# A change to a kernel

A Trainium2 kernel in raw Bass. Each change is traced through the code before it is run; then its result is given, and at the end why.

## The inputs

From the reference program:

~~~python
D_MODEL = 1024
BATCH = 1
SEQ = 256
DEPTH = 1
POOL_GROUPS = 4
POOL_WINDOWS = (2, 4, 8, 16)
POOL_GROUP_W = 128
POOL_W = POOL_GROUPS * POOL_GROUP_W
POOL_OUT_GROUP_W = D_MODEL // POOL_GROUPS
ATTN_HEADS = 16
HEAD_DIM = 64
ATTN_W = ATTN_HEADS * HEAD_DIM
Q_BLOCK = 128
N_BRANCH = 2
IN_W = POOL_W + 3 * ATTN_W + ATTN_HEADS + N_BRANCH * D_MODEL
PEER_HEADS = 8
N_KEYS = 128
N_EXPERTS = N_KEYS * N_KEYS
PEER_HALF = 128
PEER_KEY_DIM = 2 * PEER_HALF
PEER_TOPK = 16
TOK_CHUNK = 128
N_MOD = 6
EPS = 1e-6
NEG_INF = -1e30
DEPTH_2 = 2
N_A_LAYERS = DEPTH_2 // 2
N_B_LAYERS = DEPTH_2 - N_A_LAYERS
D_FF = 2816
RWKV_HEAD = 64
RWKV_HEADS = D_MODEL // RWKV_HEAD
LORA_DECAY = 64
LORA_AAA = 64
LORA_GATE = 160
RWKV_LN_EPS = 64e-5
N_SHIFT_MIX = 6
DIFF_HEAD = 64
DIFF_HEADS = D_MODEL // (2 * DIFF_HEAD)
DIFF_V_HEAD = 2 * DIFF_HEAD
NORM_EPS = 1e-6
SUBLN_EPS = 1e-5
_drawn_inputs = setup_inputs
def setup_inputs(seed=0):
    out = dict(first_inputs(seed))
    for name, value in second_inputs(seed + 1).items():
        if name != "x":
            out[name + "_2"] = value
    return out
def setup_inputs(seed=0):
    import zlib
    import numpy as np
    out = dict(_drawn_inputs(seed))
    spreads = {}
    factors = {'norm1_g': 3.675,
     'pool_scale': 4.824,
     'norm2_g': 8.656,
     'ffn_norm_2': 3.25,
     'mix_norm_2': 4.357,
     'rwkv_w1_2': 7.176,
     'rwkv_w2_2': 6.918,
     'rwkv_a0_2': 4.648,
     'rwkv_k_k_2': 64.0,
     'rwkv_k_a_2': 8.0,
     'rwkv_ln_g_2': 64.0,
     'rwkv_ln_b_2': 64.0,
     'kv_norm_2': 44.414,
     'k_norm_2': 52.389,
     'diff_q_norm_2': 64.0,
     'diff_subln_2': 64.0,
     'diff_lambda_2': 3.587}
    for name, (base, spread) in spreads.items():
        noise = np.random.default_rng([zlib.crc32(name.encode()), seed]).standard_normal(out[name].shape)
        drawn = base * np.exp(spread * noise) if base else spread * noise
        out[name] = __import__('jax').numpy.asarray(drawn.astype(out[name].dtype))
    for name, factor in factors.items():
        out[name] = (out[name] * factor).astype(out[name].dtype)
    return out
~~~

## The kernel

This version passes the check below. Parts that the changes do not touch are left out, as marked.

~~~python
import math
from contextlib import ExitStack
import concourse.bass as bass
from concourse import mybir
F32 = mybir.dt.float32
F32R = mybir.dt.float32r
U32 = mybir.dt.uint32
I32 = mybir.dt.int32
ALU = mybir.AluOpType
ACT = mybir.ActivationFunctionType
AXX = mybir.AxisListType.X
P = 128
D = 1024
T = 256
KT = D // P
TT = T // P
WRING = 3
SLOTW = 2048
CW = SLOTW // KT
EPS = 1e-6
NEG = -1e30
HEADS, DH = 16, 64
# ... lines 23 to 38 left out
def projection_number(n):
    return n - 33 * sum(n >= BASE[f"ffn{f}"] + 33 for f in range(4))
# ... lines 41 to 49 left out
        self.engine, self.done, self.count = engine, done, 0
# ... lines 51 to 56 left out
def build_program(nc, A, out):
    ctx = ExitStack()
    with ctx:
# ... lines 60 to 62 left out
        def S(name):
            if name not in sems:
                sems[name] = ctx.enter_context(nc.semaphore(name))
            return sems[name]
        w_raw = [sb(f"w_raw{i}", [P, SLOTW]) for i in range(WRING)]
        w_hi = [sb(f"w_hi{i}", [P, SLOTW], F32R) for i in range(WRING)]
        w_lo = [sb(f"w_lo{i}", [P, SLOTW], F32R) for i in range(WRING)]
        x = sb("x", [P, TT, D])
# ... lines 71 to 74 left out
        act_lo = sb("act_lo", [P, 512], F32R)
        big = sb("big", [P, 8 * SLOTW])
        aux = sb("aux", [P, 6400])
        ident = sb("ident", [P, P])
        ones = sb("ones", [P, T])
        amask = sb("amask", [P, 384])
        wkv_masks = sb("wkv_masks", [P, 5, P])
        head_pick = sb("head_pick", [P, KT // 2, HEADS // 2])
        head_rows = sb("head_rows", [HEADS // 2, D // 2])
# ... lines 84 to 88 left out
        w_f = sb("w_f", [P, KT, HEADS])
        bank = [ctx.enter_context(nc.psum_tensor(f"bank{i}", [P, 512], F32)) for i in range(8)]
        def bigs(i, count=1):
            return big[:, i * SLOTW:(i + count) * SLOTW]
        def fm(flat):
            return flat.rearrange("p (k t) -> p k t", t=T)
        def tm(flat):
            return flat.rearrange("p (a d) -> p a d", a=TT)
        def col(name, k):
            return vec[:, COL[name] + k:COL[name] + k + 1]
        squares, norm_row = tm(bigs(7)), big[:, 7 * SLOTW:7 * SLOTW + T]
# ... lines 100 to 102 left out
        silu_g = big[:, 6 * SLOTW:6 * SLOTW + 512]
        act_f = big[:, 6 * SLOTW + 512:6 * SLOTW + 1024]
# ... lines 105 to 107 left out
        h2tok = aux[:, 2 * D:4 * D].rearrange("p (a d) -> p a d", a=TT)
        MOD_SLOTS, MOD_FRONT, MOD_W = 24, 8, 2 * D
        MOD_DVE = {step: i + 1 for i, step in enumerate(
            ["c_wide", "rows0", "sh1_sc1", "scale0", "rows1", "gt1_0", "gt1_1", "sh2", "rows2", "gt2_0", "gt2_1", "sc2",
# ... lines 112 to 118 left out
            return j % 5 if j < MOD_FRONT else 4 + j % 2
        def mod_landed(j):
            return 16 * sum(mod_home(i) == mod_home(j) for i in range(j + 1))
        qT, kT, vtok = fm(bigs(0)), fm(bigs(1)), tm(bigs(2))
        upool, ga, gb = bigs(3)[:, 0:4 * T].rearrange("p (g t) -> p g t", t=T), fm(bigs(4)), fm(bigs(5))
        pool_win = bigs(3)[:, 4 * T:8 * T].rearrange("p (a t) -> p a t", t=T)
        w_pool = bigs(6)[:, 0:4 * T].rearrange("p (g d) -> p g d", g=4)
# ... lines 126 to 135 stand in the diff
            for name, count in PHASES:
                if BASE[name] <= n < BASE[name] + count:
                    j = n - BASE[name]
                    break
            def columns(w, c0):
                return w.rearrange("(k p) c -> p k c", p=P)[:, :, c0:c0 + CW]
            if name == "w_in":
# ... lines 143 to 164 left out
        def load_mod(sp, j):
            if MOD_FRONT > j >= 5:
                sp.wait_ge(S("mod_mm"), j - 4)
            elif j == MOD_FRONT:
                sp.wait_ge(S("mod_mm"), 5)
            elif j == MOD_FRONT + 1:
                sp.wait_ge(S("setup_tr"), 2)
            elif j > MOD_FRONT:
# ... lines 173 to 210 left out
        def split_hi(act, n, i, loaded):
# ... lines 212 to 214 left out
            act.activation(w_hi[i][:, :], w_raw[i][:, :], ACT.Copy).then_inc(S("w_hi"), 1)
# ... lines 216 to 249 left out
        def project(pe, n, hi, lo, mode, ready=None):
# ... lines 251 to 254 left out
            if number >= 2:
                pe.wait_ge(S(f"proj_free{number % 2}"), number // 2)
# ... lines 257 to 310 left out
        def norm_pool(pool, n):
# ... lines 312 to 320 left out
            pool.tensor_scalar(stat[:, 2:4].unsqueeze(2), ss, 1.0 / D, EPS, ALU.mult, ALU.add).then_inc(S("norm_ms"), 1)
            pool.wait_ge(S("norm_ms"), n + 1)
            pool.tensor_tensor(stat[:, 4:6], stat[:, 2:4], stat[:, 6:8], ALU.pow).then_inc(S("norm_rstd"), 1)
        def keep_warm(pe, products, b=2):
            for _ in range(products):
                pe.matmul(bank[b][:, 0:T], ident[:, :], ones[:, :], start=True, stop=True)
# ... lines 327 to 366 left out
        def norm_modulate(dve, n):
            dve.wait_ge(S("mod_dve"), MOD_DVE[f"scale{n}"])
# ... lines 369 to 374 left out
        def norm_split(dve, n):
            for half in range(2):
                dve.wait_ge(S("norm_hh"), 4 * SPLIT.index(n) + 2 * half + 2)
                k0 = 4 * half
                dve.tensor_tensor(hl[:, k0:k0 + 4, :], hf[:, k0:k0 + 4, :], hh[:, k0:k0 + 4, :].bitcast(F32),
                                  ALU.subtract).then_inc(S("act_split"), 1)
# ... lines 381 to 445 left out
        def ffn_act(act, f, hi):
# ... lines 447 to 454 left out
            def act_round(i, n):
                act.wait_ge(S("ffn_mult"), i + (FTILES * f + 1))
                act.wait_ge(S("slot_done"), n)
                act.activation(act_hi[:, :], act_f, ACT.Copy).then_inc(S("ffn_act_hi"), 1)
# ... lines 459 to 480 left out
        def ffn_dve(dve, f, lo):
# ... lines 482 to 517 left out
            for tt in range(TT):
                for half in range(2):
                    part = x[:, tt, half * 512:(half + 1) * 512]
                    dve.scalar_tensor_tensor(out=part, in0=bank[4 + 2 * tt + half][:, :], scalar=0.5, in1=part,
                                             op0=ALU.mult, op1=ALU.add).then_inc(S("x_ready"), 1)
# ... lines 523 to 550 left out
        def setup_act(act):
# ... lines 552 to 561 left out
            act.dma_start(w_pool, A["w_pool"][0].rearrange("g c d -> c g d")).then_inc(S("late_params"), 16)
        N_PARAMS, N_LATE = 16 * (7 + 7 + 4 + 1), 16 * 11
        CONSTS = {"ones": 1, "ident": 2, "causal": 4, "token_count": 5}
        pool_order = []
        def setup_pool(pool):
# ... lines 567 to 570 left out
            pool.memset(ones[:, :], 1.0).then_inc(S("consts"), 1)
            o.wait()
            pool.affine_select(out=ident[:, :], in_=ident[:, :], compare_op=ALU.not_equal, fill=1.0, base=0,
                               pattern=[[-1, P]], channel_multiplier=1).then_inc(S("consts"), 1)
            o(pool.memset(amask[:, :], 0.0))
            o.wait()
            for c0 in (0, 256):
                pool.affine_select(out=amask[:, c0:c0 + P], in_=amask[:, c0:c0 + P], compare_op=ALU.is_ge, fill=NEG,
                                   base=0, pattern=[[-1, P]], channel_multiplier=1).then_inc(S("consts"), 1)
            pool.iota(small[:, 80:96], pattern=[[1, 16]], base=1, channel_multiplier=0,
                      allow_small_or_imprecise_dtypes=True).then_inc(S("consts"), 1)
# ... lines 582 to 588 left out
        def mod_turn_pe(pe, b):
            pe.wait_ge(S("mod_dve"), MOD_DVE[f"rows{b}"])
            if b > 0:
                g0 = 2 * b - 2
                if b == 2:
                    pe.wait_ge(S("mod_dve"), MOD_DVE["gt1_1"])
# ... lines 595 to 602 left out
        def setup_pe(pe):
            pe.wait_ge(S("consts"), CONSTS["ident"])
            pe.wait_ge(S("c_loaded"), 16)
            pe.transpose(bank[4][:, 0:KT], c_rows, ident[0:KT, 0:KT]).then_inc(S("setup_tr"), 1)
            pe.wait_ge(S("mod_dve"), MOD_DVE["c_wide"])
            for j in range(MOD_FRONT):
# ... lines 609 to 613 left out
                if j == 6:
                    pe.wait_ge(S("params"), N_PARAMS)
                    pe.transpose(bank[1][:, 0:P], vec_rows[:, 0:P], ident[:, :])
                    pe.transpose(bank[1][:, P:NVEC], vec_rows[0:NVEC_B, P:2 * P], ident[0:NVEC_B, 0:NVEC_B])\
                      .then_inc(S("setup_tr"), 1)
            mod_turn_pe(pe, 0)
        def mod_rows_dve(dve, b):
# ... lines 621 to 626 left out
            dve.tensor_tensor(mod_rows, mod_bank[b][:, :], mod_bias[b], ALU.add).then_inc(S("mod_dve"), 1)
        def mod_columns(dve, b, g0, count, c0):
            dve.wait_ge(S("mod_turn"), MOD_TURN[f"tr{b}"])
            src = (bank[0] if b == 0 else mod_bank[b])[:, :].rearrange("p (j q) -> p j q", q=P)
            dve.tensor_copy(modc[:, c0:c0 + 4 * count].rearrange("p (g j) -> p j g", j=4),
                            src[:, :, 32 * g0:32 * (g0 + count):32]).then_inc(S("mod_dve"), 1)
        def mod_scale(dve, i):
            g = ("norm1_g", "norm2_g")[i]
            dve.wait_ge(S("mod_dve"), MOD_DVE[("sh1_sc1", "sc2")[i]])
            dve.scalar_tensor_tensor(out=modc[:, 32 + KT * i:32 + KT * (i + 1)],
                                     in0=modc[:, 16 * i + KT:16 * i + 2 * KT], scalar=1.0,
                                     in1=vec[:, COL[g]:COL[g] + KT], op0=ALU.add, op1=ALU.mult).then_inc(S("mod_dve"), 1)
        def mod_gates(dve, b):
            for i in range(2):
                dve.wait_ge(S("mod_turn"), MOD_TURN[f"gt{b}_{i}"])
                dve.tensor_copy((gt1 if b == 1 else gt2)[:, i * 512:(i + 1) * 512], bank[4 + i][:, :])\
                   .then_inc(S("mod_dve"), 1)
        def setup_dve(dve, lo):
            o = Order(dve, S("dve_order"))
            dve.wait_ge(S("setup_tr"), 1)
            dve.tensor_copy(c_wide, bank[4][:, 0:KT].unsqueeze(2).to_broadcast([P, KT, 32])).then_inc(S("mod_dve"), 1)
            dve.wait_ge(S("consts"), CONSTS["token_count"])
# ... lines 649 to 663 left out
        WIN = BASE["w_in"]
        Q0, K0, V0, U0, GA0, GB0 = WIN, WIN + 4, WIN + 8, WIN + 12, WIN + 14, WIN + 18
        def block1_pe(pe):
            pe.wait_ge(S("mod_dve"), MOD_DVE["sh1_sc1"])
            keep_warm(pe, 3)
            for n in range(WIN, WIN + 22):
                project(pe, n, hh, hl, "T" if V0 <= n < U0 else "F", fresh_norm(pe, 0) if n == WIN else None)
                if MOD_FRONT + n < MOD_SLOTS:
                    mod_pe(pe, MOD_FRONT + n)
                if n in (9, 17):
                    mod_turn_pe(pe, (n - 1) // 8)
                if n == WIN + 1:
                    pe.wait_ge(S("late_params"), N_LATE)
                    for k in range(KT):
# ... lines 678 to 736 stand in the diff
                    keys_pe(pe)
        def forget_softplus(act):
            o = Order(act, S("act_order"))
            act.wait_ge(S("forget_z"), 1)
            o(act.activation(ftmp, logf, ACT.Abs))
            o.wait()
            o(act.activation(ftmp, ftmp, ACT.Exp, scale=-1.0))
            o.wait()
            act.activation(ftmp, ftmp, ACT.Ln, bias=1.0).then_inc(S("softplus"), 1)
            act.wait_ge(S("consts"), CONSTS["causal"])
            act.activation(mask_r, amask[:, :], ACT.Copy).then_inc(S("att_consts"), 1)
# ... lines 748 to 754 stand in the diff
                b, free = evac_ready(act, n)
                act.activation(qT[:, 2 * j:2 * j + 2, :], b[:, :], ACT.Copy, scale=DH ** -0.5).then_inc(free, 1)
            if n == GA0:
                act.wait_ge(S("mod_mm"), MOD_SLOTS)
            if GA0 <= n:
                b, free = evac_ready(act, n)
                g, j = (ga, n - GA0) if n < GB0 else (gb, n - GB0)
                act.activation(g[:, 2 * j:2 * j + 2, :], b[:, :], ACT.Sigmoid).then_inc(free, 1)
        def block1_act(act, hi):
            hi.upto(0)
            norm_act(act, 0, hi)
            act.wait_ge(S("late_params"), N_LATE)
            for n in range(WIN, WIN + 22):
                hi.upto(n + 2)
                if n == WIN + 3:
                    forget_softplus(act)
# ... lines 771 to 798 stand in the diff
            hi.upto(BASE["w_out"] + 4)
            keys_act(act)
            hi.upto(BASE["w_out"] + 5)
        def forget_sums(dve, o):
            dve.wait_ge(S("forget_logits"), 1)
            dve.tensor_scalar(logf, bank[2][0:HEADS, 0:T], b_f, None, ALU.add).then_inc(S("forget_z"), 1)
            dve.wait_ge(S("softplus"), 1)
            o(dve.tensor_scalar(logf, logf, 0.0, None, ALU.min))
            o.wait()
            o(dve.tensor_tensor(logf, logf, ftmp, ALU.subtract))
            o.wait()
# ... lines 810 to 817 stand in the diff
                two = b[:, :].rearrange("p (a t) -> p a t", a=2)
                if n < V0:
                    v = dve.tensor_copy(kT[:, 2 * (n - K0):2 * (n - K0) + 2, :], two)
                elif n < U0:
                    v = dve.tensor_copy(vtok[:, :, CW * (n - V0):CW * (n - V0 + 1)], two)
                else:
                    v = dve.tensor_copy(upool[:, 2 * (n - U0):2 * (n - U0) + 2, :], two)
                v.then_inc(free, 1)
        def pooled_gate(dve):
            dve.wait_ge(S(f"proj_free{projection_number(GB0 - 1) % 2}"), projection_number(GB0 - 1) // 2 + 1)
            dve.wait_ge(S(f"proj_free{projection_number(GB0 - 2) % 2}"), projection_number(GB0 - 2) // 2 + 1)
            for g in range(4):
                dve.wait_ge(S("pool_out"), g + 1)
                for half in range(2):
                    k = 2 * g + half
                    v = dve.scalar_tensor_tensor(out=ga[:, k, :], in0=bank[4 + g][:, half * T:(half + 1) * T],
                                                 scalar=col("pool_scale", k), in1=ga[:, k, :],
                                                 op0=ALU.mult, op1=ALU.mult)
                v.then_inc(S("pool_mixed"), 1)
        def block1_dve(dve, lo, o):
            for n in range(WIN, WIN + 22):
# ... lines 839 to 844 left out
                if n == 10:
                    mod_gates(dve, 1)
                    mod_columns(dve, 1, 2, 2, 16)
                if n == 18:
                    mod_gates(dve, 2)
                    mod_columns(dve, 2, 0, 2, 24)
# ... lines 851 to 863 stand in the diff
                dve.wait_ge(S("att_exp"), h + 1)
# ... lines 865 to 885 stand in the diff
            win = big[:, 7 * SLOTW:8 * SLOTW].rearrange("p (b g t) -> p b g t", b=2, g=4)
            src = upool
            for b, free in ((projection_number(U0) % 2, projection_number(U0) // 2 + 1),
                            (projection_number(U0 + 1) % 2, projection_number(U0 + 1) // 2 + 1)):
                dve.wait_ge(S(f"proj_free{b}"), free)
            for level in range(4):
                shift, dst = 1 << level, win[:, level % 2, :, :]
                o(dve.tensor_tensor(dst[:, level:4, shift:T], src[:, level:4, shift:T], src[:, level:4, 0:T - shift],
                                    ALU.add))
# ... lines 895 to 897 left out
            for g, w in enumerate(POOL_WINDOWS):
                s = win[:, g % 2, g, :]
                dve.scalar_tensor_tensor(out=pooled[:, g, 16:T], in0=s[:, 16:T], scalar=1.0 / w, in1=upool[:, g, 16:T],
                                         op0=ALU.mult, op1=ALU.subtract)
                o(dve.tensor_tensor(s[:, 0:16], s[:, 0:16], inv_count[:, g, :], ALU.mult))
            o.wait()
            for g in range(4):
                dve.tensor_tensor(pooled[:, g, 0:16], win[:, g % 2, g, 0:16], upool[:, g, 0:16], ALU.subtract)\
                   .then_inc(S("pooled"), 1)
        res_count = [0]
        def split_rest(dve, values, hi_name, hi_before):
            for half in range(2):
                k = slice(4 * half, 4 * half + 4)
                dve.wait_ge(S(hi_name), hi_before + 2 * half + 2)
                dve.tensor_tensor(hl[:, k, :], values[:, k, :], hh[:, k, :].bitcast(F32), ALU.subtract)\
                   .then_inc(S("act_split"), 1)
        def residual(dve, lo, base, gate_bc=None):
            tmp = big[:, 0:2 * 512].rearrange("p (b a c) -> p b a c", b=2, a=TT)
            for j in range(4):
                lo.upto(base + j + 2)
                b, free = evac_ready(dve, base + j)
                two = b[:, :].rearrange("p (a t) -> p a t", a=TT)
                part = x[:, :, j * CW:(j + 1) * CW]
                if gate_bc is not None:
                    dve.tensor_tensor(tmp[:, j % 2], two, gate_bc[:, j * CW:(j + 1) * CW].unsqueeze(1)
                                      .to_broadcast([P, TT, CW]), ALU.mult).then_inc(free, 1)
                    dve.wait_ge(free, projection_number(base + j) // 2 + 1)
                    dve.tensor_tensor(part, part, tmp[:, j % 2], ALU.add).then_inc(S("x_ready"), 1)
                else:
                    dve.tensor_tensor(part, part, two, ALU.add).then_inc(free, 1)
                    dve.wait_ge(free, projection_number(base + j) // 2 + 1)
                    dve.sem_inc(S("x_ready"), 1)
        QRY = BASE["query"]
        UNITS, NROW = TT * PEER_HEADS, TT * PEER_HEADS * TOPK
        GROUP, LAG = 8, 12
        STEPS = NROW + LAG
        ring_rows = [big[:, s * D:(s + 1) * D] for s in range(RROWS)]
        keys_rows = big[:, 4 * SLOTW:5 * SLOTW].rearrange("p (j c) -> p j c", c=P)
        keysT = big[:, 6 * SLOTW:7 * SLOTW].rearrange("p (j n) -> p j n", n=NKEYS)
        scores_tok = big[:, 4 * SLOTW:6 * SLOTW].rearrange("p (a n) -> p a n", a=TT)
        query = big[:, 7 * SLOTW:7 * SLOTW + 1024].rearrange("p (b i t) -> p b i t", b=2, i=2)
        diag = big[:, 7 * SLOTW + 1024:8 * SLOTW].rearrange("p (s n) -> p s n", n=P)
        v_out = big[:, 6 * SLOTW:7 * SLOTW].rearrange("p (a d) -> p a d", a=TT)
        final_gain = big[:, 5 * SLOTW:5 * SLOTW + D]
# ... lines 942 to 958 left out
        def row_landed(eng, turn):
            eng.wait_ge(S(f"row{turn % RROWS}"), 16 * (turn // RROWS + 1))
        def row_consumed(eng, turn):
            eng.wait_ge(S(f"row_used{turn % RROWS}"), turn // RROWS + 1)
# ... lines 963 to 966 left out
        def keys_pe(pe):
            pe.wait_ge(S("keys"), 16)
# ... lines 969 to 972 left out
        def peer_pe(pe):
# ... lines 974 to 1001 left out
            for i in range(STEPS):
# ... lines 1003 to 1007 left out
                if i >= LAG:
                    r = i - LAG
                    turn, tt = v_turn(r), r // P
# ... lines 1011 to 1016 left out
                    mm.then_inc(S(f"row_used{turn % RROWS}"), 1)
        def keys_act(act):
            for g in range(4):
                act.wait_ge(S("keys_tr"), g + 1)
                act.activation(keysT[:, 4 * g:4 * g + 4, :], bank[4 + g][:, :], ACT.Copy).then_inc(S("keysT"), 1)
        def peer_act(act, hi):
            norm_act(act, 1, hi)
            for tt in range(TT):
                for half in range(2):
                    act.wait_ge(S("h2tok_tr"), 2 * tt + half + 1)
                    act.activation(h2tok[:, tt, half * 512:(half + 1) * 512], bank[4 + 2 * tt + half][:, :], ACT.Copy)\
                       .then_inc(S("h2tok"), 1)
            def query_out(h):
# ... lines 1030 to 1032 left out
                act.activation(query[:, h % 2], b[:, :], ACT.Copy).then_inc(S("query"), 1)
# ... lines 1034 to 1052 left out
            for i in range(STEPS):
# ... lines 1054 to 1071 left out
                if 0 <= r < NROW:
                    turn = v_turn(r)
# ... lines 1074 to 1084 left out
        def peer_pool(pool):
            norm_pool(pool, 1)
            def gather(table, r, turn):
                if turn >= RROWS:
                    row_consumed(pool, turn - RROWS)
                pool.indirect_dma_start(ring_rows[turn % RROWS], None, table,
                                        bass.IndirectOffsetOnAxis(ap=expert[:, r:r + 1], axis=0))\
                    .then_inc(S(f"row{turn % RROWS}"), 16)
# ... lines 1093 to 1109 left out
        def top16(dve, o, values, tops, indices):
            n = range(len(values))
            for b in range(2):
                part = slice(8 * b, 8 * b + 8)
# ... lines 1114 to 1126 left out
        def rank_experts(dve, o, u):
# ... lines 1128 to 1159 left out
            dve.scalar_tensor_tensor(out=expert[:, cols], in0=sel_key[:, 0], scalar=float(NKEYS), in1=sel_key[:, 1],
                                     op0=ALU.mult, op1=ALU.add).then_inc(S("experts"), 1)
# ... lines 1162 to 1165 left out
        def peer_dve(dve, lo, o):
            norm_dve(dve, 1, None)
            def dot_product(r):
                turn = u_turn(r)
                row = ring_rows[turn % RROWS]
                row_landed(dve, turn)
                dve.scalar_tensor_tensor(out=row, in0=row, scalar=1.0, in1=h2tok[:, r // P, :], op0=ALU.mult, op1=ALU.mult,
                                         accum_out=dots[:, r:r + 1]).then_inc(S(f"row_used{turn % RROWS}"), 1)
# ... lines 1174 to 1182 left out
            def add_experts(tt):
                row_consumed(dve, v_turn(tt * P + P - 1))
                for half in range(2):
                    part = slice(half * 512, (half + 1) * 512)
                    o(dve.tensor_tensor(v_out[:, tt, part], bank[4 + 2 * tt + half][:, :], gt2[:, part], ALU.mult))
                o.wait()
                dve.tensor_tensor(x[:, tt, :], x[:, tt, :], v_out[:, tt, :], ALU.add).then_inc(S("peer_x"), 1)
# ... lines 1190 to 1242 left out
        CHUNK, CHUNKS = 64, T // 64
# ... lines 1244 to 1319 left out
        def head_sums_pe(pe, i, squares):
            pe.wait_ge(S("head_squares"), 4 * (i + 1))
            for k in range(KT):
                half, i = k // 4, k % 4
# ... lines 1324 to 1339 left out
        def head_guard_dve(dve, i, scale, guard, op0, op1):
            dve.wait_ge(S("head_sums"), i + 1)
            dve.tensor_scalar(head_rstd, bank[4][0:HEADS // 2, :], scale, guard, op0, op1).then_inc(S("head_ms"), 1)
        def head_scale_dve(dve, i, values, gain):
            for kp in range(4):
                dve.wait_ge(S("head_spread"), 4 * i + kp + 1)
                part = values[:, 2 * kp:2 * kp + 2, :]
# ... lines 1347 to 1349 left out
        def rwkv_pe(pe):
# ... lines 1351 to 1366 left out
            for m in range(3):
                pe.wait_ge(S("lora_act"), m + 1)
                for kp in range(4):
# ... lines 1370 to 1372 left out
                    for k in (2 * kp, 2 * kp + 1):
                        o_ = bank[4 + q % 2][:, (k % 2) * T:(k % 2 + 1) * T]
# ... lines 1375 to 1395 left out
            for kp in range(4):
                for k in (2 * kp, 2 * kp + 1):
                    for g in range(2):
                        ch = slice(g * DH, (g + 1) * DH)
# ... lines 1400 to 1402 left out
            for b in range(2):
                pe.wait_ge(S(f"proj_free{b}"), (projection_number(RKV + 12) + 1 - b) // 2)
            for c in range(CHUNKS):
                for k in range(KT):
                    for g in range(2):
                        ch = slice(g * DH, (g + 1) * DH)
# ... lines 1409 to 1418 left out
            for kp in range(4):
                for k in (2 * kp, 2 * kp + 1):
                    for c in range(CHUNKS):
                        for g in range(2):
                            ch, col0 = slice(g * DH, (g + 1) * DH), (k % 2) * T + c * CHUNK
# ... lines 1424 to 1430 left out
        def wkv_pe(pe):
            for step in WKV:
                what, c, i = step
                tok = slice(c * CHUNK, (c + 1) * CHUNK)
                for g in range(2):
# ... lines 1436 to 1457 left out
                    def product(to, side, *terms):
                        for j in range(4):
                            for t, (lhs, rhs) in enumerate(terms):
                                for half in range(2):
                                    ch = slice(half * DH, (half + 1) * DH)
# ... lines 1463 to 1521 left out
        def wkv_pool(pool):
            for c in range(CHUNKS):
                for g in range(2):
                    m = wkv_matrices(c, g)
                    pool.wait_ge(S("wkv_dt"), 2 * c + g + 1)
                    pool.tensor_tensor(m["T"].rearrange("p (j n) -> p j n", j=4), m["Dt"].rearrange("p (j n) -> p j n", j=4),
                                       ident64.unsqueeze(1).to_broadcast([P, 4, DH]), ALU.add).then_inc(S("wkv_t"), 1)
# ... lines 1529 to 1550 left out
                        v = dve.tensor_tensor(m["T"], m["T"], second, ALU.add)
                    elif (what, i) == ("prep", 3):
                        dve.tensor_tensor(m["T"], m["T"], first, ALU.add)
                        v = dve.tensor_tensor(heads(m["RK"]), heads(second), each(up_incl), ALU.mult)
                    elif (what, i) == ("prep", 4):
                        v = dve.tensor_tensor(m["T"], m["T"], first, ALU.add)
# ... lines 1557 to 1562 left out
                        v = dve.tensor_tensor(heads(m["S"]), heads(chain_dve[:, T:2 * T]), after, ALU.mult)
                    v.then_inc(S("wkv_dve"), 1)
        def rwkv_act(act, hi):
            norm_act(act, 3, hi)
            def mix_hi(i, position):
                act.wait_ge(S("mixed"), position - 1)
                act.wait_ge(S("slot_done"), RKV + 4 * i)
                act.activation(hh[:, :, :], mixed[(position - 1) % 2], ACT.Copy).then_inc(S("mix_hi"), 1)
# ... lines 1571 to 1574 left out
            for j in range(4):
                hi.upto(RKV + j + 2)
                b, free = evac_ready(act, RKV + j)
                act.activation(rT[:, 2 * j:2 * j + 2, :], b[:, :], ACT.Copy).then_inc(free, 1)
# ... lines 1579 to 1581 left out
            act.activation(mid_a, bank[3][LORA:2 * LORA, 0:T], ACT.Copy).then_inc(S("lora_act"), 1)
# ... lines 1583 to 1621 left out
            act.activation(growth, hf[:, :, :], ACT.Exp, scale=DECAY).then_inc(S("decays"), 1)
            act.wait_ge(S("decays"), 1)
            act.activation(carry, carry, ACT.Exp, scale=-DECAY)
            act.activation(hf[:, :, :], hf[:, :, :], ACT.Exp, scale=-DECAY).then_inc(S("decays"), 1)
            act.activation(sig, sig, ACT.Exp, scale=-DECAY).then_inc(S("decays"), 1)
# ... lines 1627 to 1631 left out
            for c in range(CHUNKS):
                act.wait_ge(S("v_turned"), c + 1)
                act.activation(v_tok[:, c, :], bank[c][:, :], ACT.Copy).then_inc(S("v_tok"), 1)
# ... lines 1635 to 1651 left out
        def rwkv_dve(dve, lo, o):
# ... lines 1653 to 1744 left out
            for kp in range(4):
                dve.wait_ge(S("bonus_sum"), kp + 1)
                part = vT[:, 2 * kp:2 * kp + 2, :]
                dve.tensor_tensor(part, part, bank[4 + kp][:, :], ALU.mult).then_inc(S("bonus_v"), 1)
# ... lines 1749 to 1760 left out
            dve.tensor_scalar(y_stat, y_stat, 1.0 / DH, RWKV_EPS, ALU.mult, ALU.add).then_inc(S("y_ms"), 1)
# ... lines 1762 to 1766 left out
            for kp in range(4):
                dve.wait_ge(S("y_affine"), kp + 1)
                part = scratch[:, 2 * kp:2 * kp + 2, :]
                o(dve.tensor_tensor(part, part, vT[:, 2 * kp:2 * kp + 2, :], ALU.add))
                o.wait()
                dve.tensor_tensor(part, part, gate_fm[:, 2 * kp:2 * kp + 2, :], ALU.mult).then_inc(S("mix_scaled"), 1)
# ... lines 1773 to 1780 left out
        def head_out(act, n, values, squares, j):
# ... lines 1782 to 1784 left out
            act.wait_ge(S("head_squares"), (4 if values is k_sh else 8) + j + 1)
# ... lines 1786 to 1844 left out
        def diff_pe(pe):
# ... lines 1846 to 1854 left out
            def scores(h):
                for c in range(2):
                    if h >= 1:
                        pe.wait_ge(S("df_masked"), 2 * h - 1 + c)
                    ch = slice(DH * c, DH * (c + 1))
                    for qt in range(TT):
                        mm = pe.matmul(bank[2 + c][:, key_span(qt)], q_df[ch, h, qt * P:(qt + 1) * P],
                                       k_sh[ch, h, 0:P * (qt + 1)], start=True, stop=True)
                    mm.then_inc(S("df_scores"), 1)
            def turn(h):
                pe.wait_ge(S("df_attn"), h + 1)
                if h >= 2:
                    pe.wait_ge(S("df_pT"), h - 1)
                for j in range(3):
                    mm = pe.transpose(bank[4 + h % 2][:, j * P:(j + 1) * P], df_s[:, h % 3, 0, j * P:(j + 1) * P],
                                      ident[:, :])
                mm.then_inc(S("df_turned"), 1)
            def values(h):
                pe.wait_ge(S("df_pT"), h + 1)
                if h >= 2:
                    pe.wait_ge(S("df_out"), h - 1)
                for qt, j, kt in ((0, 0, 0), (1, 1, 0), (1, 2, 1)):
                    mm = pe.matmul(bank[6 + h % 2][:, qt * P:(qt + 1) * P], df_pT[:, h % 2, j * P:(j + 1) * P],
                                   v_sh[:, kt, h * P:(h + 1) * P], start=(kt == 0), stop=(kt == qt))
                mm.then_inc(S("df_pv"), 1)
# ... lines 1880 to 1895 left out
        def diff_act(act, hi):
# ... lines 1897 to 1900 left out
            act.activation(lam_exp, lam_exp, ACT.Exp).then_inc(S("lam_exp"), 1)
# ... lines 1902 to 1906 left out
            def exps(h):
                for c in range(2):
                    act.wait_ge(S("df_max"), 2 * h + c + 1)
                    for qt in range(TT):
                        s = df_s[:, h % 3, c, key_span(qt)]
                        a = act.activation(s, s, ACT.Exp, bias=df_max[:, h % 3, c, qt:qt + 1],
                                           accum_out=df_sum[:, h % 3, c, qt:qt + 1])
                    a.then_inc(S("df_exp"), 1)
            def copy_out(h):
                act.wait_ge(S("df_turned"), h + 1)
                if h >= 2:
                    act.wait_ge(S("df_pv"), h - 1)
                act.activation(df_pT[:, h % 2, :], bank[4 + h % 2][:, 0:384], ACT.Copy).then_inc(S("df_pT"), 1)
# ... lines 1920 to 1938 left out
            for kp in range(4):
                act.wait_ge(S("mix_scaled"), kp + 5)
                act.activation(hh[:, 2 * kp:2 * kp + 2, :], hf[:, 2 * kp:2 * kp + 2, :], ACT.Copy).then_inc(S("mix_out_hi"), 1)
            hi.upto(BASE["diff_o"] + 5)
        def diff_dve(dve, lo, o):
# ... lines 1944 to 1948 left out
            dve.tensor_reduce(lam_exp, lam_products, AXX, ALU.add).then_inc(S("lam_sums"), 1)
            norm_dve(dve, 7, lambda k: col("mix1", k))
            dve.wait_ge(S("lam_exp"), 1)
            dve.scalar_tensor_tensor(out=lam_row, in0=lam_exp[:, 1:2], scalar=-LAM_INIT, in1=lam_exp[:, 0:1],
                                     op0=ALU.add, op1=ALU.subtract).then_inc(S("lam_row"), 1)
# ... lines 1954 to 2097 left out
~~~

## The check

Each version is built for the chip and then run in the instruction-level simulator with its race detector on. The run must end, and the outputs must be finite and agree with the reference within bounds. A version can fail by a data race, a semaphore race, a deadlock, NaN or inf, wrong values, a read of memory that it has not written, or a refusal by the build. The simulator fills memory that was never written with NaN and refuses most reads of bytes that still belong to an earlier tile.

## Change 1, to the kernel above

~~~diff
--- before.py
+++ after.py
@@ -126,10 +126,11 @@
         pooled = bigs(6)[:, 4 * T:8 * T].rearrange("p (g t) -> p g t", g=4)
         inv_count = small[:, 0:64].rearrange("p (g t) -> p g t", g=4)
         logf, cumf, negf, ftmp = (aux[0:HEADS, 4096 + i * T:4096 + (i + 1) * T] for i in range(4))
-        att_s = big[:, 7 * SLOTW:7 * SLOTW + 4 * 384].rearrange("p (b n) -> p b n", b=4)
-        att_pT = big[:, 6 * SLOTW:6 * SLOTW + 768].rearrange("p (b n) -> p b n", b=2)
+        att_s = big[:, 6 * SLOTW:6 * SLOTW + 6 * 384].rearrange("p (b n) -> p b n", b=6)
+        att_pT = big[:, 6 * SLOTW + 6 * 384:6 * SLOTW + 10 * 384].rearrange("p (b n) -> p b n", b=4)
         mask_r, ident_r = act_hi[:, 0:384], act_hi[:, 384:512]
-        negf_hi, negf_lo = act_lo[0:HEADS, 0:T], act_lo[0:HEADS, T:2 * T]
+        negf_pair, negf_hi, negf_lo = act_lo[0:48, 0:384], act_lo[0:HEADS, 0:384], act_lo[32:48, 0:384]
+        head_choice = act_lo[0:48, 384:400]
         b_f = small[0:HEADS, 64:65]
         att_stat = aux[:, 5120:5120 + 8 * 4].rearrange("p (b n) -> p b n", b=4)
         def slot_source(n):
@@ -678,59 +679,69 @@
                         mm = pe.matmul(bank[2][0:HEADS, 0:T], w_f[:, k, :], hf[:, k, :], start=(k == 0),
                                        stop=(k == KT - 1))
                     mm.then_inc(S("forget_logits"), 1)
-            pe.wait_ge(S("pooled"), 4)
-            pe.wait_ge(S("mod_dve"), MOD_DVE["sc2"])
-            for g in range(4):
-                for half in range(2):
-                    mm = pe.matmul(bank[4 + g][:, half * T:(half + 1) * T], w_pool[:, g, half * P:(half + 1) * P],
-                                   pooled[:, g, :], start=True, stop=True)
-                mm.then_inc(S("pool_out"), 1)
-            pe.wait_ge(S("pool_mixed"), 4)
             pe.wait_ge(S("att_consts"), 4)
             for b in range(2):
                 pe.wait_ge(S(f"proj_free{b}"), projection_number(U0) // 2)
-            def scores(h):
-                po, k = DH * (h % 2), h // 2
-                if h >= 2:
-                    pe.wait_ge(S("att_exp"), h - 1)
+            def scores(p):
+                if p == 1:
+                    for b in range(2):
+                        pe.wait_ge(S(f"proj_free{b}"), projection_number(GB0 + 4) // 2)
+                elif p >= 2:
+                    pe.wait_ge(S("att_exp"), 2 * p - 2)
+                outs = [bank[2 - 2 * (p % 2) + e] for e in range(2)]
+                for e in range(2):
+                    pe.matmul(outs[e][:, 0:384], ident_r, mask_r, start=True, stop=False)
+                    pe.matmul(outs[e][:, 0:384], head_choice[:, 2 * p + e:2 * p + e + 1].to_broadcast([48, P]), negf_pair,
+                              start=False, stop=False)
                 for qt in range(TT):
                     n_keys = P * (qt + 1)
-                    o_ = bank[2 + h % 2][:, P * qt:P * qt + n_keys]
-                    pick = ident_r[0:HEADS, h:h + 1].to_broadcast([HEADS, P])
-                    pe.matmul(o_, qT[po:po + DH, k, qt * P:(qt + 1) * P], kT[po:po + DH, k, 0:n_keys],
-                              start=True, stop=False)
-                    for part in (negf_hi, negf_lo):
-                        pe.matmul(o_, pick, part[:, 0:n_keys], start=False, stop=False)
-                    mm = pe.matmul(o_, ident_r, mask_r[:, P * qt:P * qt + n_keys], start=False, stop=True)
-                mm.then_inc(S("att_scores"), 1)
-            def turn(h):
-                pe.wait_ge(S("att_p"), h + 1)
-                if h >= 2:
-                    pe.wait_ge(S("att_pT"), h - 1)
-                for j in range(3):
-                    mm = pe.transpose(bank[4 + h % 2][:, j * P:(j + 1) * P], att_s[:, h % 4, j * P:(j + 1) * P],
-                                      ident[:, :])
-                mm.then_inc(S("att_turned"), 1)
-            def values(h):
-                po = DH * (h % 2)
-                pe.wait_ge(S("att_pT"), h + 1)
-                if h % 2 == 0 and h >= 4:
-                    pe.wait_ge(S("att_out"), h // 2 - 1)
-                o_ = bank[6 + (h // 2) % 2][po:po + DH, :]
+                    for e in range(2):
+                        ch = slice(DH * e, DH * (e + 1))
+                        mm = pe.matmul(outs[e][:, P * qt:P * qt + n_keys], qT[ch, p, qt * P:(qt + 1) * P],
+                                       kT[ch, p, 0:n_keys], start=False, stop=True)
+                        if qt == TT - 1:
+                            mm.then_inc(S("att_scores"), 1)
+            def pool_product():
+                pe.wait_ge(S("pooled"), 4)
+                pe.wait_ge(S("mod_dve"), MOD_DVE["sc2"])
+                for g in range(4):
+                    for half in range(2):
+                        mm = pe.matmul(bank[4 + g][:, half * T:(half + 1) * T], w_pool[:, g, half * P:(half + 1) * P],
+                                       pooled[:, g, :], start=True, stop=True)
+                    mm.then_inc(S("pool_out"), 1)
+            def turn(p):
+                if p == 0:
+                    pe.wait_ge(S("pool_mixed"), 4)
+                for h in (2 * p, 2 * p + 1):
+                    pe.wait_ge(S("att_p"), h + 1)
+                    if h >= 2:
+                        pe.wait_ge(S("att_pT"), h - 1)
+                    for j in range(3):
+                        mm = pe.transpose(bank[4 + h % 2][:, j * P:(j + 1) * P], att_s[:, h % 6, j * P:(j + 1) * P],
+                                          ident[:, :])
+                    mm.then_inc(S("att_turned"), 1)
+            def values(p):
+                pe.wait_ge(S("att_pT"), 2 * p + 2)
+                if p >= 2:
+                    pe.wait_ge(S("att_out"), p - 1)
                 for qt, j, kt in ((0, 0, 0), (1, 1, 0), (1, 2, 1)):
-                    mm = pe.matmul(o_[:, qt * P:(qt + 1) * P], vtok[:, kt, h * DH:(h + 1) * DH],
-                                   att_pT[:, h % 2, j * P:(j + 1) * P], start=(kt == 0), stop=(kt == qt))
+                    for e in range(2):
+                        h, ch = 2 * p + e, slice(DH * e, DH * (e + 1))
+                        mm = pe.matmul(bank[6 + p % 2][ch, qt * P:(qt + 1) * P], vtok[:, kt, h * DH:(h + 1) * DH],
+                                       att_pT[:, h % 4, j * P:(j + 1) * P], start=(kt == 0), stop=(kt == qt))
                 mm.then_inc(S("att_pv"), 1)
-            for h in range(HEADS + 4):
-                if h < HEADS:
-                    scores(h)
-                if h < 3:
-                    keep_warm(pe, 3, 7)
-                if 3 <= h <= HEADS + 2:
-                    turn(h - 3)
-                if h >= 4:
-                    values(h - 4)
+            PAIRS = HEADS // 2
+            scores(0)
+            pool_product()
+            scores(1)
+            keep_warm(pe, 6, 6)
+            for p in range(2, PAIRS + 2):
+                turn(p - 2)
+                if p < PAIRS:
+                    scores(p)
+                values(p - 2)
             keep_warm(pe, 2)
+            pe.wait_ge(S("att_exp"), HEADS)
             for n in range(BASE["w_out"], BASE["w_out"] + 4):
                 project(pe, n, hh, hl, "T", fresh(pe, "y1_hi", 0, 2, "y1") if n == BASE["w_out"] else None)
                 if n == BASE["w_out"] + 1:
@@ -748,7 +759,9 @@
             act.wait_ge(S("consts"), CONSTS["ident"])
             act.activation(ident_r, ident[:, :], ACT.Copy).then_inc(S("att_consts"), 1)
             act.wait_ge(S("cumf"), 2)
-            act.activation(negf_hi, negf, ACT.Copy).then_inc(S("att_consts"), 1)
+            act.wait_ge(S("negf_base"), 2)
+            act.activation(negf_hi[:, 0:P], negf[:, 0:P], ACT.Copy)
+            act.activation(negf_hi[:, P:384], negf, ACT.Copy).then_inc(S("att_consts"), 1)
         def block1_gate_out(act, n):
             j = n - WIN
             if Q0 <= n < K0:
@@ -771,28 +784,30 @@
                 block1_gate_out(act, n)
             def exps(h):
                 act.wait_ge(S("att_max"), h + 1)
-                if h >= 4:
-                    act.wait_ge(S("att_turned"), h - 3)
+                if h >= 6:
+                    act.wait_ge(S("att_turned"), h - 5)
                 for qt in range(TT):
                     keys = slice(P * qt, P * qt + P * (qt + 1))
-                    a = act.activation(att_s[:, h % 4, keys], bank[2 + h % 2][:, keys], ACT.Exp,
+                    a = act.activation(att_s[:, h % 6, keys], bank[2 - 2 * (h // 2 % 2) + h % 2][:, keys], ACT.Exp,
                                        bias=att_stat[:, h % 4, qt:qt + 1], accum_out=att_stat[:, h % 4, 2 + qt:3 + qt])
                 a.then_inc(S("att_exp"), 1)
             def copy_out(h):
                 act.wait_ge(S("att_turned"), h + 1)
-                if h >= 2:
-                    act.wait_ge(S("att_pv"), h - 1)
-                act.activation(att_pT[:, h % 2, :], bank[4 + h % 2][:, 0:384], ACT.Copy).then_inc(S("att_pT"), 1)
+                if h >= 4:
+                    act.wait_ge(S("att_pv"), h // 2 - 1)
+                act.activation(att_pT[:, h % 4, :], bank[4 + h % 2][:, 0:384], ACT.Copy).then_inc(S("att_pT"), 1)
             def y1_hi(kp):
                 act.wait_ge(S("att_out"), 2 * kp + 2)
                 act.activation(hh[:, 2 * kp:2 * kp + 2, :], hf[:, 2 * kp:2 * kp + 2, :], ACT.Copy).then_inc(S("y1_hi"), 1)
-            for h in range(HEADS + 3):
-                if h < HEADS:
-                    exps(h)
-                if h >= 3:
-                    copy_out(h - 3)
-                if h in (12, 16, 18):
-                    y1_hi((h - 12) // 3)
+            for p in range(HEADS // 2 + 2):
+                if p >= 2:
+                    copy_out(2 * p - 4)
+                    copy_out(2 * p - 3)
+                if p < HEADS // 2:
+                    exps(2 * p)
+                    exps(2 * p + 1)
+                if p in (5, 7, 9):
+                    y1_hi((p - 5) // 2)
             act.wait_ge(S("att_out"), HEADS // 2)
             act.dma_start(keys_rows, A["peer_sub_keys"][0].rearrange("h i n c -> n (h i) c")).then_inc(S("keys"), 16)
             y1_hi(3)
@@ -810,8 +825,14 @@
             dve.tensor_tensor_scan(cumf, ones[0:HEADS, :], logf, 0.0, ALU.mult, ALU.add).then_inc(S("cumf"), 1)
             dve.wait_ge(S("cumf"), 1)
             dve.tensor_scalar(negf, cumf, -1.0, None, ALU.mult).then_inc(S("cumf"), 1)
+            dve.wait_ge(S("consts"), CONSTS["causal"])
+            dve.tensor_scalar(negf_pair, amask[0:48, :], 0.0, None, ALU.mult).then_inc(S("negf_base"), 1)
+            dve.tensor_tensor(head_choice, ident[0:48, 0:HEADS], ident[0:48, 32:32 + HEADS], ALU.add)\
+               .then_inc(S("negf_base"), 1)
             dve.wait_ge(S("att_consts"), 3)
-            dve.tensor_tensor(negf_lo, negf, negf_hi.bitcast(F32), ALU.subtract).then_inc(S("att_consts"), 1)
+            dve.tensor_tensor(negf_lo[:, 0:P], negf[:, 0:P], negf_hi[:, 0:P].bitcast(F32), ALU.subtract)
+            dve.tensor_tensor(negf_lo[:, P:384], negf, negf_hi[:, P:384].bitcast(F32), ALU.subtract)\
+               .then_inc(S("att_consts"), 1)
         def block1_out(dve, n):
             if K0 <= n < GA0:
                 b, free = evac_ready(dve, n)
@@ -851,13 +872,13 @@
                     mod_scale(dve, 1)
                 if n == GA0:
                     pool_windows(dve, o)
-            pooled_gate(dve)
             def row_max(h):
                 dve.wait_ge(S("att_scores"), h + 1)
                 if h >= 4:
                     dve.wait_ge(S("att_p"), h - 3)
                 for qt in range(TT):
-                    v = dve.tensor_reduce(att_stat[:, h % 4, qt:qt + 1], bank[2 + h % 2][:, P * qt:P * qt + P * (qt + 1)],
+                    v = dve.tensor_reduce(att_stat[:, h % 4, qt:qt + 1],
+                                          bank[2 - 2 * (h // 2 % 2) + h % 2][:, P * qt:P * qt + P * (qt + 1)],
                                           AXX, ALU.max, negate=True)
                 v.then_inc(S("att_max"), 1)
             def normalise(h):
@@ -865,21 +886,25 @@
                 o(dve.reciprocal(att_stat[:, h % 4, 4:6], att_stat[:, h % 4, 2:4]))
                 o.wait()
                 for qt in range(TT):
-                    s = att_s[:, h % 4, P * qt:P * qt + P * (qt + 1)]
+                    s = att_s[:, h % 6, P * qt:P * qt + P * (qt + 1)]
                     v = dve.tensor_scalar(s, s, att_stat[:, h % 4, 4 + qt:5 + qt], None, ALU.mult)
                 v.then_inc(S("att_p"), 1)
             def gate(k):
-                dve.wait_ge(S("att_pv"), 2 * k + 2)
+                dve.wait_ge(S("att_pv"), k + 1)
                 dve.tensor_tensor(hf[:, k, :], bank[6 + k % 2][:, 0:T], gb[:, k, :], ALU.mult).then_inc(S("att_gated"), 1)
                 dve.wait_ge(S("att_gated"), k + 1)
                 dve.tensor_tensor(hf[:, k, :], hf[:, k, :], ga[:, k, :], ALU.add).then_inc(S("att_out"), 1)
-            for h in range(HEADS + 6):
-                if h < HEADS:
-                    row_max(h)
-                if 1 <= h <= HEADS:
-                    normalise(h - 1)
-                if h >= 7 and h % 2 == 1:
-                    gate((h - 7) // 2)
+            for p in range(HEADS // 2 + 3):
+                if p < HEADS // 2:
+                    row_max(2 * p)
+                    row_max(2 * p + 1)
+                if p == 0:
+                    pooled_gate(dve)
+                if 1 <= p <= HEADS // 2:
+                    normalise(2 * p - 2)
+                    normalise(2 * p - 1)
+                if p >= 3:
+                    gate(p - 3)
             split_rest(dve, hf, "y1_hi", 0)
             residual(dve, lo, BASE["w_out"], gt1)
         def pool_windows(dve, o):
~~~

### Trace

1. Hunks in order.
- Buffers: `att_s` moves from slot 7 of `big` (4 buffers) to slot 6 (6 buffers). `att_pT` moves to offset 6*SLOTW+2304 (4 buffers). `act_lo` gains `negf_pair` and `head_choice`; `negf_hi` and `negf_lo` stay in it with other slices.
- PE: `scores`, `turn` and `values` work on head pairs. Scores use banks 2,3 (even p) and 0,1 (odd p). The pool product becomes `pool_product()`, called after `scores(0)`. The `pool_mixed` wait moves into `turn(0)`. `keep_warm(pe, 6, 6)` is new, and a wait for `att_exp` 16 precedes `w_out`.
- ACT: `negf_hi` is written in two pieces after a new semaphore `negf_base`. `exps`, `copy_out` and `y1_hi` follow pairs.
- DVE: it writes the `negf_pair` zeros, `head_choice` and `negf_lo`. `pooled_gate` moves after `row_max(0)` and `row_max(1)`. `normalise` and `gate` follow pairs.

2. Layout in slot 6, as float offsets. `w_pool = bigs(6)[:, 0:4 * T]` is 0..1023 and `pooled` is 1024..2047. `att_s` buffer b is 384b..384b+383, so buffer 0 is 0..383, buffer 1 is 384..767, buffer 2 is 768..1151, buffer 3 is 1152..1535 and buffer 5 is 1920..2303. `att_pT` is 2304..3839, which ends inside slot 7 (4095). Buffers 0 and 1 therefore lie on `w_pool` groups 0 to 2, and buffers 2 to 5 on the rest of `w_pool`, on `pooled` and on the start of `win`.

3. The bias operands. `head_choice` is `ident[0:48, 0:16] + ident[0:48, 32:48]`: row r has a one in column h for r = h and r = 32+h, so a broadcast column picks hi plus lo. Rows 16..31 of `negf_pair` are amask times 0.0, a finite zero. `negf_hi[:, 0:P]` takes negf 0..127 and `negf_hi[:, P:384]` takes negf 0..255, matching the key layout (128 for qt 0, 256 for qt 1). The two inputs of the `negf_lo` subtract both start at partition 0; only the output starts at 32. Ordering: DVE zeros, then `negf_base` 2, ACT hi, `att_consts` 3, DVE lo, `att_consts` 4, and PE waits for 4. All bytes are written before the first read.

4. PSUM flags in `scores`. Per bank, the mask product over 0:384 has `start=True`; the bias and the q·k products accumulate with `start=False` onto columns already written. The two heads use row tiles 0 and 64 but different banks, so the Trainium skill's PSUM page warning about row tiles sharing a bank does not bite. In `values` the two heads write partitions 0..63 and 64..127, separate quadrants. The qt 1 start comes after the qt 0 group is finished. The numbers hold.

5. Banks 0,1 for `scores(1)`: the wait is `projection_number(GB0 + 4) // 2` = 22 // 2 = 11 on both `proj_free`, so projections 20 and 21 have been evacuated. Before `w_out`, `att_exp` 16 covers the last readers of banks 0,1. Banks 2,3 for `scores(0)` come before the `sc2` wait. Whether `mod_bank[2]` could lie there is decided in left-out lines and stays open.

6. Could the loops deadlock? PE `turn(0)` needs `att_p` 2, from `normalise` at DVE p=1, after `row_max(3)`, which needs `scores(1)`, already issued. `pool_mixed` 4 comes from DVE p=0. `scores(2)` needs `att_exp` 2, given at ACT p=0. `values(0)` needs `att_pT` 2, from ACT p=2 before `exps(4)`. Middle trip, p=4: `values(2)` needs `att_out` 1, from `gate(0)` at DVE p=3, which needs `att_pv` 1 from PE p=2. Last, `values(7)` at PE p=9 needs `att_pT` 16, given at ACT p=9, after `att_turned` 16. No cycle appears in the printed lines.

7. Does anything keep `exps(0)` off `w_pool` until `pool_product` has read it? PE order is `scores(0)`, then `pool_product()`. `scores(0)` raises `att_scores` to 2. DVE `row_max(0)` needs only `att_scores` 1 and raises `att_max` to 1. ACT `exps(0)` waits for `att_max` 1; its only other wait is `if h >= 6`. It then writes `att_s[:, 0, ...]`, offsets 0..383, which hold `w_pool` groups 0 and 1. `exps(1)` writes 384..767, groups 1 and 2. Meanwhile PE reads `w_pool[:, g, ...]` for g = 0..3. No wait on `pool_out` or `pool_mixed` stands in ACT's path. The write and the read are unordered: a data race on SBUF. From `exps(2)` on, `att_max` 3 implies `scores(1)`, issued on PE after the product. MATMULs complete in order by the TensorE page, so those later buffers are ordered.

8. The removed `pool_mixed` wait and the new `keep_warm`. `pool_product` writes banks 4..7. DVE `pooled_gate` reads `bank[4 + g]` after `pool_out` g+1; g=2 reads bank 6. PE continues with `scores(1)`, which waits only for `proj_free`, then `keep_warm(pe, 6, 6)`: six products with `start=True` into `bank[6][:, 0:T]`. The wait `pool_mixed` 4 comes only afterwards, in `turn(0)`. Does the `proj_free` wait imply that the gate has read bank 6? No: ACT raises it by the sigmoid evacuations of the GB projections, and DVE's gate is not involved. So the warm-up writes bank 6 while, or before, DVE reads the half 0 product there. That is a PE write against a DVE read on one bank and all four quadrants with no ordering, and the stale-free result for k=4 is lost if the warm-up lands first. The old code waited for `pool_mixed` 4 before any warm-up in bank 7.

9. Other reuse. `keep_warm(pe, 2)` at the end writes bank 2, last read for p=6. `values(7)` waited for `att_pT` 16, and ACT ran `exps(13)` earlier in its queue, so that one closes. `att_pT` buffer h % 4 is reused after `att_pv` h//2-1: for h=4, 1, which covers heads 0 and 1. `att_s` reuse at h=6 waits for `att_turned` 1, correct.

10. Weighing. Two unordered pairs stand in the printed lines: ACT's exponentials over `w_pool` against PE's pool products, and PE's warm-up in bank 6 against DVE's `pooled_gate`. Both are missing orderings on every schedule, so the race detector should object whichever way timing falls. Wrong values could follow but would be met later. The forecast is a data race.

Verdict before the run: it fails with a data race (chance of passing: 3 in 100).

### Result

The version failed with a data race.

~~~text
PsumBankConflict: PSUM bank conflict (core 0): PE WRITE(bank3) and the earlier PE WRITE(bank3) both use PSUM bank 3, partitions 0-31, and nothing orders them: the earlier instruction is PE instruction #1204 and engine PE is only synchronized with PE instructions through #1104. PSUM collision: two Tensor Engine matmuls from different row tiles (stationary operands at SBUF partitions 0 and 64, tiling mode 64x128) write the same PSUM bank quadrant (partitions 0-127 and 0-127) without ordering. The PE array runs different row tiles of one tiling mode concurrently; on trn2 this is NRT error 1004 (PSUM_COLLISION) at 4 or more fp32 columns per matmul and silently wrong sums at 1-2 columns.
Prior Instruction I-9144 :  PE Matmult out=[dt.float32@bank3_set:[[512, 128], [1, 384]]] in=[dt.float32r@act_lo_set:[[512, 48], [1, 384]], dt.float32r@act_lo_set+385:[[512, 48], [0, 128]]] start_tensor_calc=False stop_tensor_calc=False tile_size=(64, 128) tile_position=(0, 0) 
Current Instruction I-9146 :  PE Matmult out=[dt.float32@bank3_set:[[512, 128], [1, 128]]] in=[dt.float32@big_set+1050624:[[16384, 64], [1, 128]], dt.float32@big_set+1048576:[[16384, 64], [1, 128]]] start_tensor_calc=False stop_tensor_calc=True tile_size=(64, 128) tile_position=(64, 0) 
~~~

## Trying a fix

The message names two PE writes of bank 3 in scores(0), e=1. The earlier, I-9144, is the bias product: 48 rows of act_lo, tile (64, 128) at (0, 0). The current, I-9146, is q·k on partitions 64..127, same tiling mode, position (64, 0). Step 4 compared only the two heads' q·k; it missed the bias, whose K became 48 when negf_pair stacked hi and lo. Every odd head repeats this. The bias can occupy the full array, as the mask product does; the old code already had full-array masks before later q·k products in one bank. Zero rows 48..127 supply that without changing sums. The unordered pairs of steps 7 and 8 remain: exps(0) needs pool_out 4, and the bank 6 warm-up needs pool_mixed 3.

~~~diff
--- before.py
+++ after.py
@@ -130,6 +130,6 @@
         att_pT = big[:, 6 * SLOTW + 6 * 384:6 * SLOTW + 10 * 384].rearrange("p (b n) -> p b n", b=4)
         mask_r, ident_r = act_hi[:, 0:384], act_hi[:, 384:512]
-        negf_pair, negf_hi, negf_lo = act_lo[0:48, 0:384], act_lo[0:HEADS, 0:384], act_lo[32:48, 0:384]
-        head_choice = act_lo[0:48, 384:400]
+        negf_pair, negf_hi, negf_lo = act_lo[:, 0:384], act_lo[0:HEADS, 0:384], act_lo[32:48, 0:384]
+        head_choice = act_lo[:, 384:400]
         b_f = small[0:HEADS, 64:65]
         att_stat = aux[:, 5120:5120 + 8 * 4].rearrange("p (b n) -> p b n", b=4)
@@ -692,5 +692,5 @@
                 for e in range(2):
                     pe.matmul(outs[e][:, 0:384], ident_r, mask_r, start=True, stop=False)
-                    pe.matmul(outs[e][:, 0:384], head_choice[:, 2 * p + e:2 * p + e + 1].to_broadcast([48, P]), negf_pair,
+                    pe.matmul(outs[e][:, 0:384], head_choice[:, 2 * p + e:2 * p + e + 1].to_broadcast([P, P]), negf_pair,
                               start=False, stop=False)
                 for qt in range(TT):
@@ -735,4 +735,5 @@
             pool_product()
             scores(1)
+            pe.wait_ge(S("pool_mixed"), 3)
             keep_warm(pe, 6, 6)
             for p in range(2, PAIRS + 2):
@@ -785,4 +786,6 @@
             def exps(h):
                 act.wait_ge(S("att_max"), h + 1)
+                if h == 0:
+                    act.wait_ge(S("pool_out"), 4)
                 if h >= 6:
                     act.wait_ge(S("att_turned"), h - 5)
@@ -827,6 +830,6 @@
             dve.tensor_scalar(negf, cumf, -1.0, None, ALU.mult).then_inc(S("cumf"), 1)
             dve.wait_ge(S("consts"), CONSTS["causal"])
-            dve.tensor_scalar(negf_pair, amask[0:48, :], 0.0, None, ALU.mult).then_inc(S("negf_base"), 1)
-            dve.tensor_tensor(head_choice, ident[0:48, 0:HEADS], ident[0:48, 32:32 + HEADS], ALU.add)\
+            dve.tensor_scalar(negf_pair, amask[:, :], 0.0, None, ALU.mult).then_inc(S("negf_base"), 1)
+            dve.tensor_tensor(head_choice, ident[:, 0:HEADS], ident[:, 32:32 + HEADS], ALU.add)\
                .then_inc(S("negf_base"), 1)
             dve.wait_ge(S("att_consts"), 3)
~~~

The bias now has 128 contraction rows, so no two row tiles of one mode write a score bank; its extra rows are finite zeros in both operands. Neither new wait closes a cycle: pool_product needs nothing from exps, and pooled_gate needs only scores(0) and the product. The remaining risk is a further unordered pair hidden by the early stop, such as one resting on mod_bank or another left-out line. The printed waits cover the rest, so a pass is likelier than not. Chance of passing: 77 in 100.

The patched version stopped with an error in the simulator.

~~~text
RuntimeError: I-9148: start=False matmul into bank2 outside an open accumulation group in that PSUM bank (none started, already stopped, or the data belongs to another group): missing start=True?
~~~

### A second try, on top of the first

The first fault is gone: the run passed the first q·k products of both heads, and a fault that the earlier stop hid now shows. I-9148 is a start=False matmul into bank2 with no open group. In scores(0), the mask product opens one group per bank over columns 0:384 and the bias continues it. The q·k product of qt=0 then has stop=True, which closes the bank's group, although qt=1 still adds to columns 128:384 with start=False. By order of issue, I-9148 is that qt=1 product of e=0. Change 1 merged two groups, one per qt, into one but kept both stops. The repair is to stop only at the last product, qt == TT - 1. A fresh start=True at qt=1 would discard mask and bias there. In values each qt has its own start and stop, so nothing changes there.

~~~diff
--- before.py
+++ after.py
@@ -699,5 +699,5 @@
                         ch = slice(DH * e, DH * (e + 1))
                         mm = pe.matmul(outs[e][:, P * qt:P * qt + n_keys], qT[ch, p, qt * P:(qt + 1) * P],
-                                       kT[ch, p, 0:n_keys], start=False, stop=True)
+                                       kT[ch, p, 0:n_keys], start=False, stop=(qt == TT - 1))
                         if qt == TT - 1:
                             mm.then_inc(S("att_scores"), 1)
~~~

Each score bank now has one start, at the mask, and one stop, at its last q·k product, before row_max reads it through att_scores. The sums stay the same. Two risks remain: values interleaves the two heads' groups in one bank on partitions 0..63 and 64..127, which a group check kept per bank alone would refuse, and the run has not yet reached the later waits. Both weigh less than the printed orderings in favour. Chance of passing: 77 in 100.

The patched version passed the check.

The run confirms that the full-height bias and the single stop clear both reported faults; the patched version was not run on a chip. It cures them, but neither new wait was tested alone. `exps(0)` gives up its overlap with `pool_product`, and its wait is stronger than needed: buffer 0 lies on groups 0 and 1, and buffer 1, which `exps(1)` writes under the same wait, on groups 1 and 2, so `pool_out` 3 would do for both. `pooled_gate` does not need "only scores(0) and the product": it first waits for two `proj_free` counts.

## Why change 1 failed

The rule that decides the case stands in the message and on the Trainium skill's PSUM page: two row tiles of one tiling mode may not write one bank quadrant concurrently. A run on a chip is exposed to this fault: the page measured error 1004 at 4 or more columns, and these products write 384 and 128.

The kernel before the change also mixed partitions in one bank for odd heads: `pick` had 16 rows from partition 0, while q·k began at partition 64. Likely the 16 rows ran in another tiling mode; no message prints that.

The second fault has its own rule: in the simulator a product with `start=False` and, like these, no `skip_group_check` needs an open group in its bank on the quadrants it writes, and the stop of such a product closes that group on those quadrants even when it names other columns. The old loop gave each `qt` its own start and stop. On the chip a stop has no observable effect, by the PSUM page, so this fault would not have changed the sums there.

The trace in hindsight. The forecast of a data race was right, but by a wrong cause: step 10 ranked two other pairs, and the reported one is a third. Step 4's conclusion that the row-tile warning "does not bite" is false: it compares only the two heads, whose q·k products do use different banks, and leaves out the bias. Step 10's "Two unordered pairs stand" omits it too, though it lies in `scores(0)`, ahead of both.

Step 4 also looked at the start flags in `scores` and passed over the stop at `qt` 0, which the second message refused.

Steps 7 and 8 follow from printed lines, but no run reported either pair. The patched version orders both with a wait. Step 5's `mod_bank` doubt rested on left-out lines; no conflict was reported there in the passing run.

To carry over. When a matmul of fewer than 128 rows writes a PSUM bank, as this folded bias does, compare its row tile and tiling mode with those of every matmul that writes the same quadrants of that bank with no ordering between them, within one head as well as between heads. When groups are merged, merge their stops as well as their starts.
